# A change to a kernel

A Trainium2 kernel in Tile. Each change is traced through the code before it is run; then its result is given, and at the end why.

## The inputs

From the reference program:

~~~python
D_MODEL = 1024
BATCH = 1
SEQ = 1024
DEPTH = 1
N_MIXERS = 2
N_ATTN_LAYERS = (DEPTH + N_MIXERS - 1) // N_MIXERS
N_FOURIER_LAYERS = DEPTH // N_MIXERS
N_DIFF_HEADS = 8
DIFF_HEAD_DIM = D_MODEL // N_DIFF_HEADS // 2
DIFF_V_DIM = 2 * DIFF_HEAD_DIM
Q_BLOCK = 128
N_FOURIER_GROUPS = 4
FOURIER_GROUP_DIM = D_MODEL // N_FOURIER_GROUPS
N_EXPERT_GROUPS = 4
EXPERTS_PER_GROUP = 4
N_EXPERTS = N_EXPERT_GROUPS * EXPERTS_PER_GROUP
EXPERT_TOP_K = 2
D_EXPERT = D_MODEL // 2
N_ADA = 6
ADA_INIT_SCALE = 0.5
EPS = 1e-6
kernel_name = "hybrid_diffattn_fnet_hmoe_adaln"
_drawn_inputs = setup_inputs
def setup_inputs(seed: int = 0) -> dict:
    key = jax.random.key(seed)
    ks = jax.random.split(key, 24)
    D = D_MODEL
    def nrm(k, shape, scale):
        return jax.random.normal(k, shape, jnp.float32) * scale
    return {
        "x": nrm(ks[0], (BATCH, SEQ, D), 1.0),
        "c": nrm(ks[1], (BATCH, D), 1.0),
        "ada_w": nrm(ks[2], (DEPTH, D, N_ADA * D), ADA_INIT_SCALE * D ** -0.5),
        "ada_b": nrm(ks[3], (DEPTH, N_ADA * D), 0.02),
        "norm_mix": 1.0 + nrm(ks[4], (DEPTH, D), 0.02),
        "norm_ffn": 1.0 + nrm(ks[5], (DEPTH, D), 0.02),
        "attn_w_in": nrm(ks[6], (N_ATTN_LAYERS, D, 3 * D), D ** -0.5),
        "attn_lam_q1": nrm(ks[7], (N_ATTN_LAYERS, DIFF_HEAD_DIM), 0.1),
        "attn_lam_k1": nrm(ks[8], (N_ATTN_LAYERS, DIFF_HEAD_DIM), 0.1),
        "attn_lam_q2": nrm(ks[9], (N_ATTN_LAYERS, DIFF_HEAD_DIM), 0.1),
        "attn_lam_k2": nrm(ks[10], (N_ATTN_LAYERS, DIFF_HEAD_DIM), 0.1),
        "attn_subln": 1.0 + nrm(ks[11], (N_ATTN_LAYERS, DIFF_V_DIM), 0.02),
        "attn_w_out": nrm(ks[12], (N_ATTN_LAYERS, N_DIFF_HEADS * DIFF_V_DIM, D), (N_DIFF_HEADS * DIFF_V_DIM) ** -0.5),
        "fourier_w_in": nrm(ks[13], (N_FOURIER_LAYERS, D, D), D ** -0.5),
        "fourier_w_out": nrm(ks[14], (N_FOURIER_LAYERS, D, D), D ** -0.5),
        "router_group_w": nrm(ks[15], (DEPTH, D, N_EXPERT_GROUPS), D ** -0.5),
        "router_group_b": nrm(ks[16], (DEPTH, N_EXPERT_GROUPS), 0.01),
        "router_expert_w": nrm(ks[17], (DEPTH, D, N_EXPERT_GROUPS, EXPERTS_PER_GROUP), D ** -0.5),
        "router_expert_b": nrm(ks[18], (DEPTH, N_EXPERT_GROUPS, EXPERTS_PER_GROUP), 0.01),
        "expert_w_gate": nrm(ks[19], (DEPTH, N_EXPERTS, D, D_EXPERT), D ** -0.5),
        "expert_w_up": nrm(ks[20], (DEPTH, N_EXPERTS, D, D_EXPERT), D ** -0.5),
        "expert_w_down": nrm(ks[21], (DEPTH, N_EXPERTS, D_EXPERT, D), D_EXPERT ** -0.5),
        "norm_final": 1.0 + nrm(ks[22], (D,), 0.02),
    }
def setup_inputs(seed=0):
    import zlib
    import numpy as np
    out = dict(_drawn_inputs(seed))
    spreads = {}
    factors = {'norm_mix': 8.0,
     'norm_ffn': 5.288,
     'attn_lam_q1': 41.56,
     'attn_lam_k1': 60.744,
     'attn_lam_q2': 8.0,
     'attn_lam_k2': 8.0,
     'attn_subln': 7.882,
     'router_group_b': 8.0,
     'router_expert_b': 8.0,
     'norm_final': 8.038}
    for name, (base, spread) in spreads.items():
        noise = np.random.default_rng([zlib.crc32(name.encode()), seed]).standard_normal(out[name].shape)
        drawn = base * np.exp(spread * noise) if base else spread * noise
        out[name] = __import__('jax').numpy.asarray(drawn.astype(out[name].dtype))
    for name, factor in factors.items():
        out[name] = (out[name] * factor).astype(out[name].dtype)
    return out
~~~

## The kernel

This version passes the check below. Parts that the changes do not touch are left out, as marked.

~~~python
import concourse.bass as bass
import concourse.tile as tile
from concourse import mybir
F32 = mybir.dt.float32
F32R = mybir.dt.float32r
BF = mybir.dt.bfloat16
F16 = mybir.dt.float16
I32 = mybir.dt.int32
AF = mybir.ActivationFunctionType
OP = mybir.AluOpType
AX = mybir.AxisListType
PSUM = bass.MemoryType.PSUM
DRAM = bass.MemoryType.DRAM
P = 128
S = 1024
D = 1024
KT = D // P
TB = S // P
H = 8
DH = 64
G = 4
E = 4
NE = G * E
# ... lines 24 to 27 left out
def f(ap):
    return ap.bitcast(F32)
def build(tc, x, c, ada_w, ada_b, norm_mix, norm_ffn, w_in, lq1, lk1, lq2, lk2, subln, w_out,
# ... lines 31 to 34 left out
    ada_w = ada_w[0]
# ... lines 36 to 39 left out
    const = tc.alloc_tile_pool(name="const", bufs=1)
    dram = tc.alloc_tile_pool(name="dram", bufs=1, space=DRAM)
    od = dram.tile([H, P, S], F32, name="od")
# ... lines 43 to 55 left out
    hpool = tc.alloc_tile_pool(name="hT", bufs=1)
    hH = [hpool.tile([P, S], F32R, name="hH%d" % k) for k in range(KT)]
    hL = [hpool.tile([P, S], F32R, name="hL%d" % k) for k in range(KT)]
    wpool = tc.alloc_tile_pool(name="w", bufs=2)
    WB = 2
    negd_pool = tc.alloc_tile_pool(name="negd", bufs=1)
# ... lines 62 to 65 left out
    ps = tc.alloc_tile_pool(name="ps", bufs=1, space=PSUM)
    st = tc.alloc_tile_pool(name="start", bufs=1)
    def ps_s():
        return ps.tile([P, S], F32, name="S", bufs=2)
    def ps_mm():
        return ps.tile([P, 512], F32, name="mm", bufs=2)
    def ps_tp():
        return ps.tile([P, 4, P], F32, name="tp")
    def ps_av():
        return ps.tile([P, 512], F32, name="av")
    LD = 16
    def ld_tile():
        return st.tile([P, D], F32, name="ld", bufs=LD)
    crow = st.tile([8, P], F32, name="crow")
    nc.sync.dma_start(crow, c.rearrange("b (k p) -> (b k) p", p=P))
    xb = []
    for t in range(TB):
        xt = ld_tile()
        nc.sync.dma_start(xt, x[t * P:(t + 1) * P])
        xb.append(xt)
    rows = st.tile([32, P], F32, name="rows")
# ... lines 87 to 91 left out
    KQ = KT // NQ
    adv = ada_w[:, 0:2 * D].rearrange("(k p) (j n) -> p k j n", p=P, j=2)
# ... lines 94 to 101 left out
    Q, K, V = {}, {}, {}
    WS = {}
    def load_raw_w(h, m, raw=None):
        if raw is None:
            raw = wpool.tile([P, KT, P], F32, name="wraw", bufs=2)
# ... lines 107 to 109 left out
    def split_w(h, m, raw, pool=None, eng=nc.gpsimd):
        nb = 1 if pool else 2
        wh = (pool or wpool).tile([P, KT, P], F32R, name="wh", bufs=nb)
        wl = (pool or wpool).tile([P, KT, P], F32R, name="wl", bufs=nb)
        nc.scalar.copy(wh, raw)
        eng.tensor_tensor(wl, raw, f(wh), op=OP.subtract)
        WS[h, m] = (wh, wl)
# ... lines 117 to 121 left out
    idn = st.tile([P, P], F32, name="idn")
# ... lines 123 to 128 left out
    condc = const.tile([P, KT], F32, name="condc")
    cond = st.tile([P, KT], F32, name="cond")
# ... lines 131 to 134 left out
    xT = st.tile([P, KT, S], F32, name="xT")
    ss = st.tile([P, TB], F32, name="ss")
    rst = st.tile([P, TB], F32, name="rst")
    def square(t):
        nc.scalar.activation(ps_s(), xb[t], AF.Square, accum_out=ss[:, t:t + 1])
    def macc_step(qt, k):
        a = aw[qt, k]
        if k == 0:
            MA[qt] = st.tile([P, 2, QC], F32, name="macc", bufs=1)
            nc.vector.tensor_scalar(MA[qt], a, condc[:, 0:1], None, op0=OP.mult)
        else:
            nc.vector.scalar_tensor_tensor(MA[qt], a, condc[:, k:k + 1], MA[qt], op0=OP.mult, op1=OP.add)
    MA = {}
    pc = ps_av()
# ... lines 149 to 151 left out
    nc.scalar.activation(cond, cols[:, 0:8], AF.Exp, scale=-1.0)
    nc.vector.tensor_scalar(cond, cond, 1.0, None, op0=OP.add)
    nc.vector.reciprocal(cond, cond)
    nc.vector.tensor_tensor(condc, cond, cols[:, 0:8], op=OP.mult)
    nc.vector.scalar_tensor_tensor(negd, negd, -1.0, negd, op0=OP.mult, op1=OP.min)
    late = []
    for t in range(TB):
# ... lines 159 to 161 left out
        nc.scalar.activation(r, ss[:, t:t + 1], AF.Ln, scale=1.0 / D, bias=epst)
        nc.scalar.activation(r, r, AF.Exp, scale=-0.5)
        nc.gpsimd.tensor_scalar(xb[t], xb[t], r, 1.0, op0=OP.mult, op1=OP.mult)
        for kk in range(2):
            if t % 2 == 0:
                pt = ps_mm().rearrange("p (a b) -> p a b", b=P)
            else:
                pt = ps_tp() if kk == 0 else ps_av().rearrange("p (a b) -> p a b", b=P)
            for i in range(4):
                k = kk * 4 + i
                nc.tensor.transpose(pt[:, i], xb[t][:, k * P:(k + 1) * P], ident)
            dst = xT[:, kk * 4:kk * 4 + 4, t * P:(t + 1) * P]
            if t >= 6 and kk == 1:
                late.append((dst, pt))
            else:
                nc.vector.tensor_copy(dst, pt)
        if t == 3:
            pc = ps_av()
            nc.tensor.transpose(pc[:, 0:25], rows[0:25], ident[0:25, 0:25])
            nc.vector.tensor_copy(cols[:, 8:33], pc[:, 0:25])
    while late:
        nc.scalar.copy(*late.pop())
# ... lines 184 to 188 left out
    def mod_quarter(qt):
        pm = ps_av()
# ... lines 191 to 194 left out
        r = slice(qt * KQ, (qt + 1) * KQ)
        nc.vector.tensor_tensor(shcol[:, r], pm[:, 0:KQ], cols[:, 16 + qt * KQ:16 + (qt + 1) * KQ], op=OP.add)
        nc.vector.tensor_tensor(scol[:, r], pm[:, KQ:2 * KQ], cols[:, 24 + qt * KQ:24 + (qt + 1) * KQ], op=OP.add)
        nc.vector.scalar_tensor_tensor(scol[:, r], scol[:, r], 1.0, cols[:, 8 + qt * KQ:8 + (qt + 1) * KQ],
                                       op0=OP.add, op1=OP.mult)
        ks = range(qt * KQ, (qt + 1) * KQ)
        for k in ks:
            nc.scalar.activation(hH[k], xT[:, k], AF.Identity, scale=scol[:, k:k + 1], bias=shcol[:, k:k + 1])
            x2[k] = ld_tile()
            nc.gpsimd.tensor_scalar(x2[k], xT[:, k], scol[:, k:k + 1], shcol[:, k:k + 1],
                                    op0=OP.mult, op1=OP.add)
        for k in range(KT if qt + 1 < NQ else 0):
            macc_step(qt + 1, k)
        for k in ks:
            eng = nc.gpsimd if k < 2 * KQ + 1 else nc.vector
            eng.tensor_tensor(hL[k], x2[k], f(hH[k]), op=OP.subtract)
    def chain_mm(pq, h, m, ch, k):
        wh, wl = WS[h, m]
        n = slice(ch * 512, (ch + 1) * 512)
        for i, (w, t) in enumerate(((wh, hH), (wh, hL), (wl, hH))):
            nc.tensor.matmul(pq, w[:, k], t[k][:, n], start=(k == 0 and i == 0), stop=(k == KT - 1 and i == 2))
            yield
    def quarter_chains(qt, ms, at=None):
        for k in range(qt * KQ, (qt + 1) * KQ):
            if at and k == qt * KQ + 1:
                at()
            for i in range(3):
                for m, ch in ms:
                    wh, wl = WS[0, m]
                    w, t = ((wh, hH), (wl, hH), (wh, hL))[i]
                    nc.tensor.matmul(chains[m, ch], w[:, k], t[k][:, ch * 512:(ch + 1) * 512],
                                     start=(k == 0 and i == 0), stop=(k == KT - 1 and i == 2))
    kp, qp = ps_s(), ps_s()
    chains = {(1, 0): kp[:, 0:512], (1, 1): kp[:, 512:1024], (0, 0): qp[:, 0:512], (2, 0): ps_mm(), (2, 1): ps_mm()}
# ... lines 229 to 231 left out
    split_w(0, 2, wr[2], st, nc.vector)
# ... lines 233 to 240 left out
    lamv = st.tile([P, 4, DH], F32, name="lamv")
    for i, a in enumerate((lq1, lk1, lq2, lk2)):
        nc.sync.dma_start(lamv[:, i], bcast(a))
    lsum = st.tile([P, 2], F32, name="lsum")
    for i in range(2):
        lj = st.tile([P, DH], F32, name="lj")
        nc.vector.tensor_tensor(lj, lamv[:, 2 * i], lamv[:, 2 * i + 1], op=OP.mult)
        nc.vector.tensor_reduce(lsum[:, i:i + 1], lj, axis=AX.X, op=OP.add)
    nc.scalar.activation(lsum, lsum, AF.Exp)
    nc.vector.tensor_tensor(nlam, lsum[:, 1:2], lsum[:, 0:1], op=OP.subtract)
    nc.vector.tensor_scalar(nlam, nlam, LAM_INIT, None, op0=OP.subtract)
    zr = st.tile([P, 256], F32, name="zr")
# ... lines 253 to 256 left out
    st.release()
    at = tc.alloc_tile_pool(name="attn", bufs=1, reuse_waits="tile")
    at2 = tc.alloc_tile_pool(name="attn2", bufs=1, side="right", reuse_waits="tile")
    def evac_q(h, ch, pq):
        sc = DH ** -0.5 * 2.0 ** (h + 1)
        a = at.tile([P, 2, 512], F32R, name="Q", bufs=3)
        nc.scalar.activation(a[0:64, 0], pq[0:64], AF.Copy, scale=sc)
        nc.scalar.activation(a[64:128, 1], pq[64:128], AF.Copy, scale=sc)
        nc.vector.scalar_tensor_tensor(a[64:128, 0], pq[0:64], sc, f(a[0:64, 0]), op0=OP.mult, op1=OP.subtract)
        nc.vector.scalar_tensor_tensor(a[0:64, 1], pq[64:128], sc, f(a[64:128, 1]), op0=OP.mult, op1=OP.subtract)
        Q[h, ch] = a
    def evac_k(h, ch, pk):
        if ch == 0:
            K[h, 0] = at.tile([P, 3, S], F32R, name="K", bufs=2)
        b = K[h, ch] = K[h, 0]
        n = slice(ch * 512, (ch + 1) * 512)
        nc.scalar.copy(b[:, 0, n], pk)
        if h == 0:
            nc.scalar.copy(b[64:128, 1, n], pk[0:64])
            nc.scalar.copy(b[0:64, 2, n], pk[64:128])
        nc.vector.tensor_tensor(b[0:64, 1, n], pk[0:64], f(b[0:64, 0, n]), op=OP.subtract)
        nc.vector.tensor_tensor(b[64:128, 2, n], pk[64:128], f(b[64:128, 0, n]), op=OP.subtract)
        if h:
            nc.gpsimd.tensor_copy(b[64:128, 1, n], f(b[0:64, 0, n]))
            nc.gpsimd.tensor_copy(b[0:64, 2, n], f(b[64:128, 0, n]))
    def evac_v(h, ch, pv):
        vt = at2.tile([P, 512], F32, name="vt", tag="macc2") if (h, ch) == (H - 1, 1) else at.tile([P, 512], F32, name="vt")
# ... lines 284 to 293 stand in the diff
        V[h, ch] = v
# ... lines 295 to 301 stand in the diff
        yield
        load_split(h, 0)
        for ch in range(2):
            pq = yield from mm_gen(h, 1, ch)
            evac_k(h, ch, pq)
        pq = yield from mm_gen(h, 0, 0)
        evac_q(h, 0, pq)
        load_split(h, 2)
        pq = yield from mm_gen(h, 2, 0)
        vt = evac_v(h, 0, pq)
        pq = ps_mm()
        if h == H - 1:
            qq = ps_mm()
            for k in range(KT):
                yield from chain_mm(pq, h, 2, 1, k)
                yield from chain_mm(qq, h, 0, 1, k)
# ... lines 318 to 325 stand in the diff
            return
        for k in range(KT):
            if k == 4:
                yield from finish_v(h, 0, vt)
            yield from chain_mm(pq, h, 2, 1, k)
        vt = evac_v(h, 1, pq)
        pq = ps_mm()
        for k in range(KT):
            if k == 4:
                yield from finish_v(h, 1, vt)
            yield from chain_mm(pq, h, 0, 1, k)
# ... lines 337 to 342 stand in the diff
                next(fill_q[0][1])
                n -= 1
            except StopIteration:
                fill_q.pop(0)
    def until(d, key):
        while key not in d:
            fill(1)
    def qk(h, qb):
        ch, qo = divmod(qb, 4)
        until(K, (h, 1))
        until(Q, (h, ch))
        a = Q[h, ch]
        b = K[h, 1]
        q = slice(qo * P, (qo + 1) * P)
        slope = 2.0 ** -(h + 1)
        es, rs = [], []
        sps = [ps_s(), ps_s()]
        for m in range(2):
            for kc in range(2):
                n = slice(kc * 512, (kc + 1) * 512)
                nc.tensor.matmul(sps[m][:, n], a[:, m, q], b[:, 1 + m, n], start=True, stop=False)
        for kc in range(2):
            for m in range(2):
                n = slice(kc * 512, (kc + 1) * 512)
                r = slice(64 * m, 64 * m + 64)
                nc.tensor.matmul(sps[m][:, n], a[r, m, q], b[r, 0, n], start=False, stop=True)
        for m in range(2):
            e = at2.tile([P, S], F32, name="E", bufs=4)
            mn = at2.tile([P, 1], F32, name="mn", bufs=4)
            w0 = 896 - P * qb
            nc.vector.tensor_tensor_reduce(out=e, in0=sps[m], in1=negd[:, w0:w0 + S], op0=OP.add, op1=OP.min,
                                           scale=-slope, scalar=3.0e38, accum_out=mn)
            sm = at2.tile([P, 1], F32, name="sm", bufs=4)
            nc.scalar.activation(e, e, AF.Exp, bias=mn, scale=-1.0, accum_out=sm)
            r = at2.tile([P, 1], F32, name="r", bufs=4)
            nc.vector.reciprocal(r, sm)
# ... lines 379 to 385 stand in the diff
    AT = {}
    def tr(h, qb, a, kk):
        if qb % 2 == 0 and kk == 0:
            AT[h, qb // 2] = (at2.tile([P, KT, 256], F32R, name="aH", bufs=2),
                              at2.tile([P, KT, 256], F32R, name="aL", bufs=2))
        th, tl = AT[h, qb // 2]
        q = slice((qb % 2) * P, (qb % 2) * P + P)
        pt = ps_tp()
        for i in range(4):
            k = kk * 4 + i
            nc.tensor.transpose(pt[:, i], a[:, k * P:(k + 1) * P], ident)
        with tc.high_priority(offset=60):
            nc.scalar.copy(th[:, kk * 4:kk * 4 + 4, q], pt)
            nc.vector.tensor_tensor(tl[:, kk * 4:kk * 4 + 4, q], pt, f(th[:, kk * 4:kk * 4 + 4, q]), op=OP.subtract)
    def av(h, qp):
        until(V, (h, 0))
        until(V, (h, 1))
        th, tl = AT[h, qp]
        po = ps_av()
        o = po[:, 0:256]
        for k in range(KT):
            v = V[h, k // 4]
            vk = slice((k % 4) * P, (k % 4) * P + P)
            nc.tensor.matmul(o, v[:, 0, vk], th[:, k], start=(k == 0), stop=False)
            nc.tensor.matmul(o, v[:, 0, vk], tl[:, k], start=False, stop=False)
            nc.tensor.matmul(o, v[:, 1, vk], th[:, k], start=False, stop=(k == KT - 1))
# ... lines 412 to 417 stand in the diff
        nc.tensor.matmul(ms, onesm, sq, start=True, stop=True)
        nc.scalar.activation(sq, ms, AF.Ln, bias=epst)
# ... lines 420 to 444 stand in the diff
            nc.sync.dma_start(modd[j // 2:j // 2 + 1, (j % 2) * 512:(j % 2) * 512 + 512], bb)
    A = {}
    q1 = ps_av()
    for k in range(KT):
        for _ in chain_mm(q1, 0, 0, 1, k):
            pass
    evac_k(0, 0, chains[1, 0])
    evac_k(0, 1, chains[1, 1])
    evac_q(0, 0, chains[0, 0])
    gens = {1: qkv_gen(1)}
    next(gens[1])
    v0 = [evac_v(0, ch, chains[2, ch]) for ch in range(2)]
    A[0, 0] = qk(0, 0)
    for ch in range(2):
        for _ in finish_v(0, ch, v0[ch]):
            pass
    evac_q(0, 1, q1)
    start_order.__exit__(None, None, None)
    tc.no_sync_barrier()
    def post_consts():
        cst = at.tile([P, 3, D], F32, name="K", bufs=2)
        g1b, sh2b, s2b = (cst[:, i] for i in range(3))
        nfb = at.tile([P, D], F32, name="V", bufs=4)
        nc.sync.dma_start(g1b, bcast(modd[0:1]))
# ... lines 469 to 490 stand in the diff
        for i, h in enumerate(range(H)[hs]):
            WR[h] = raw[:, i]
    def split_wo(h):
        for i, n in enumerate(("hH%d", "hL%d")):
            WO[i].append(hpool.tile([P, D], F32R, name="wo", tag=n % h))
        if h in WRAW:
            load_wo(slice(h, h + 1), wpool.tile([P, 1, D], F32, name="wraw", bufs=2))
        if h == H - 1:
            for i in range(2):
                r = slice(i * 512, (i + 1) * 512)
                a = at2.tile([P, 512], F32, name="aw2", bufs=2)
                nc.sync.dma_start(a, w_out[:, h, r])
                nc.scalar.copy(WO[0][h][:, r], a)
# ... lines 504 to 528 stand in the diff
            for h in hs:
                for s, (w, wt) in enumerate(((oH, WO[0]), (oH, WO[1]), (oL, WO[0]))):
                    nc.tensor.matmul(py, w[:, h], wt[h][:, ns], start=(h == 0 and s == 0), stop=(h == H - 1 and s == 2))
                    yield
        def chunk(t, n, py=None):
            ns = slice(n * 512, (n + 1) * 512)
            if py is None:
                py = ps_mm()
                yield from sums(t, n, py, range(H))
            a, xt, sq, rst = st[t][2:6]
            nc.vector.tensor_tensor(a[:, ns], py, g1b[:, ns], op=OP.mult)
            nc.vector.tensor_tensor(xt[:, ns], xt[:, ns], a[:, ns], op=OP.add)
            nc.vector.tensor_tensor(a[:, ns], xt[:, ns], s2b[:, ns], op=OP.mult)
            nc.scalar.activation(py, xt[:, ns], AF.Square, accum_out=sq[:, n:n + 1])
            if n == 0:
                nc.scalar.activation(sq[:, 0:1], sq[:, 0:1], AF.Identity, scale=1.0 / D, bias=epst)
            else:
                nc.scalar.activation(rst, sq[:, 1:2], AF.Ln, scale=1.0 / D, bias=sq[:, 0:1])
                nc.scalar.activation(rst, rst, AF.Exp, scale=-0.5)
                nc.sync.dma_start(accd[t * P:(t + 1) * P], xt)
        def trans(t, kk, pt=None):
            a = st[t][2]
            if kk == 0:
                st[t].append(at.tile([P, KT, P], F32, name="Q", bufs=3))
            h2T = st[t][6]
            if pt is None:
                pt = ps_tp() if kk == 0 else ps_av().rearrange("p (a b) -> p a b", b=P)
            for i in range(4):
                k = kk * 4 + i
                nc.tensor.transpose(pt[:, i], a[:, k * P:(k + 1) * P], ident)
                yield
            nc.scalar.copy(h2T[:, kk * 4:kk * 4 + 4], pt)
        def write_h2(t):
            a, rst = st[t][2], st[t][5]
            nc.vector.scalar_tensor_tensor(a, a, rst, sh2b, op0=OP.mult, op1=OP.add)
            nc.sync.dma_start(h2d[t * P:(t + 1) * P], a)
        def router(t, ks, pl):
            h2T = st[t][6]
            for k in ks:
                nc.tensor.matmul(pl, h2T[:, k], wr20[:, k], start=(k == 0), stop=(k == KT - 1))
                yield
            if k == KT - 1:
# ... lines 571 to 607 stand in the diff
        write_h2(t - 1)
        c1 = chunk(t, 1)
        for _ in range(12):
            next(c1)
        yield from trans(t, 0, ps_s()[:, 0:512].rearrange("p (a b) -> p a b", b=P))
        yield from router(t - 1, range(KT), pl_tp())
        for _ in c1:
            yield
        pl = ps_s()[:, 0:20]
        yield from router(t, range(4), pl)
        yield from trans(t, 1)
        yield from router(t, range(4, KT), pl)
        a = st[t][2]
        nc.scalar.activation(a, a, AF.Copy, scale=st[t][5])
        nc.gpsimd.tensor_tensor(a, a, sh2b, op=OP.add)
        nc.sync.dma_start(h2d[t * P:(t + 1) * P], a)
        last_order.__exit__(None, None, None)
    wr20 = negd_pool.tile([P, KT, 20], F32, name="wr20")
    nc.sync.dma_start(wr20[:, :, 0:4], rgw[0].rearrange("(k p) g -> p k g", p=P))
    nc.sync.dma_start(wr20[:, :, 4:20], rew[0].rearrange("(k p) g e -> p k (g e)", p=P))
    br20 = negd_pool.tile([P, 20], F32, name="br20")
    nc.sync.dma_start(br20[:, 0:4], bcast(rgb))
# ... lines 630 to 660 stand in the diff
    NP = 12
    NSLOT = 14
    HP = 100
    NRAW = 12
    NRAW1 = 8
    NEARLY = 3
    CNT = 62
    XPH = (74, 86)
    SMM = 80
    OH = 40
    NARM = 2
    GAT = 198
# ... lines 673 to 675 left out
    def raw_tile():
        pool, nb = (mwr, NRAW1) if nrt[0] % NRAW < NRAW1 else (mw, NRAW - NRAW1)
        nrt[0] += 1
        return pool.tile([P, 1024], F32, name="wraw", bufs=nb)
    def load_raw(e, i):
        raw = raw_tile()
        if i < 8:
            src = (wg if i % 2 == 0 else wu)[0, e].rearrange("(k p) n -> p k n", p=P)
            hf, kk = i // 4, (i // 2) % 2
            nc.sync.dma_start(raw.rearrange("p (k n) -> p k n", k=4),
                              src[:, kk * 4:kk * 4 + 4, hf * 256:hf * 256 + 256])
# ... lines 687 to 694 left out
    def slots_to(n):
        while nheld[0] < n:
            WP[divmod(nheld[0], NP)] = slot_tiles()
            nheld[0] += 1
    def split_hi(e, i):
        slots_to(e * NP + i + 1)
        nc.scalar.copy(WP[e, i][0], RAW[e, i])
    def split_lo(e, i, eng=None):
        high, low = WP[e, i]
        eng = eng or (nc.gpsimd if i in PLO else nc.vector)
        eng.tensor_tensor(low, RAW[e, i], f(high), op=OP.subtract)
# ... lines 706 to 709 left out
    def raw_to(n):
        while nraw[0] < min(n, NE * NP):
            load_raw(*divmod(nraw[0], NP))
            nraw[0] += 1
    def split_to(n):
        while nsplit[0] < min(n, NE * NP):
            split_piece(*divmod(nsplit[0], NP))
            split_done(1)
    def split_done(n):
        nsplit[0] += n
        raw_to(nsplit[0] + NRAW)
    PLO = (8, 11)
    EVAC = 52
    N0 = 20
    SPL = [(0, split_hi, 4), (0, split_lo, 4), (0, split_hi, 5), (0, split_lo, 5), (2, split_hi, 6), (3, split_hi, 7),
           (30, split_lo, 6), (48, split_hi, 8), (48, split_lo, 8), (50, split_lo, 7), (50, split_hi, 10), (50, split_lo, 10),
           (69, split_hi, 9), (70, split_lo, 9), (72, split_hi, 11), (80, split_lo, 11)]
    now[0] = 64
    fill(6)
    norm_pend = av(*pend)
    fill(12)
    av_norm(*norm_pend)
    at2.release()
    mwr = tc.alloc_tile_pool(name="moewr", bufs=1, side="right", reuse_waits="tile")
    raw_to(NRAW1)
    for i in range(NEARLY):
        split_hi(0, i)
        split_lo(0, i, nc.gpsimd)
    nsplit[0] = NEARLY
    fill(1 << 30)
    at.release()
    ps.release()
    negd_pool.release()
    wpool.release()
    hpool.release()
    mp = tc.alloc_tile_pool(name="moe", bufs=1, reuse_waits="tile")
    mps = tc.alloc_tile_pool(name="moep", bufs=1, space=PSUM, reuse_waits="tile")
# ... lines 747 to 814 left out
    oG = next(fm)
    ge = rtile("ge", TB, 4)
    v.tensor_tensor(ge, gl, gmax[:, :, None].to_broadcast([P, TB, 4]), op=OP.subtract)
    nc.scalar.activation(ge, ge, AF.Exp)
    next(fm)
    next(fm)
# ... lines 821 to 824 left out
    es = rtile("es", TB, E)
    v.tensor_reduce(es, t16.rearrange("p t g e -> p t e g"), axis=AX.X, op=OP.add)
    v.tensor_reduce(gw, ge, axis=AX.X, op=OP.add)
    fm = first_max("o1", es, m1)
    o1 = next(fm)
    v.reciprocal(gw, gw)
    next(fm)
    next(fm)
    lim = rtile("lim", TB, E)
    v.tensor_scalar(lim, o1, 0.5, -3.0e38, op0=OP.subtract, op1=OP.mult)
    v.tensor_tensor(es, es, lim, op=OP.min)
    fm = first_max("o2", es, m2)
    o2 = next(fm)
    v.tensor_tensor(d2, m2, m1, op=OP.subtract)
    nc.scalar.activation(d2, d2, AF.Exp)
    next(fm)
    v.memset(ob, 1.0)
    next(fm)
    t4 = rtile("t4", TB, E)
    v.tensor_tensor(t4, o1, o2, op=OP.add)
    v.tensor_scalar(w1, d2, 1.0, None, op0=OP.add)
# ... lines 846 to 857 left out
    v.scalar_tensor_tensor(pos1, ppos, 1.0, mkb, op0=OP.add, op1=OP.mult)
# ... lines 859 to 864 left out
    def gate_parts():
# ... lines 866 to 868 left out
        v.tensor_tensor(ew, ew, t4, op=OP.add)
        v.tensor_tensor(gates, oGb, ew[:, :, None, :].to_broadcast([P, TB, G, E]), op=OP.mult)
        for i in range(3):
            v.tensor_copy(aux[:, :, :, 3 + i], gr)
            if i < 2:
                v.tensor_tensor(gr, gr, aux[:, :, :, 3 + i], op=OP.subtract)
    def slots(e, nb, base=None):
# ... lines 876 to 878 left out
        else:
            oh = mp.tile([P, TB, n], BF, name="ohl", tag="hs")
# ... lines 881 to 883 left out
        else:
            for t in range(TB):
                v.tensor_scalar(oh[:, t, :n], io1[:, :n], base, pos1[:, t, e:e + 1], op0=OP.add, op1=OP.is_equal)
        return oh
    def slots_mm(e, nb, oh):
# ... lines 889 to 895 left out
        if nb == 2:
            g.memset(ax[M2:, 1], 0.0)
            nc.scalar.copy(ax[:M2, 1], pi[:M2, 1])
        nc.scalar.copy(ax[:, 0], pi[:, 0])
        tt = mp.tile([P, 2, 4], F32, name="tt", bufs=4)
        idx = mp.tile([P, 2], I32, name="ix", bufs=4)
        g.tensor_scalar(tt[:, :nb, 0], ax[:, :nb, 2], njn, pj, op0=OP.mult, op1=OP.add)
        g.tensor_tensor(tt[:, :nb, 1], ax[:, :nb, 0], ax[:, :nb, 1], op=OP.add)
        g.tensor_tensor(tt[:, :nb, 2], tt[:, :nb, 0], tt[:, :nb, 1], op=OP.add)
        g.tensor_copy(idx[:, :nb], tt[:, :nb, 2])
        g.tensor_tensor(tt[:, :nb, 2], ax[:, :nb, 3], ax[:, :nb, 4], op=OP.add)
        g.tensor_tensor(tt[:, :nb, 3], tt[:, :nb, 2], ax[:, :nb, 5], op=OP.add)
# ... lines 908 to 915 left out
    def xpose(xg, XT=None):
        if XT is None:
            XT = mp.tile([P, 2, KT, P], F32R, name="XT", bufs=2)
        for kk in range(2):
            pt = mps.tile([P, 4, P], F32, name="xt", bufs=2)
            for i in range(4):
                k = kk * 4 + i
                nc.tensor.transpose(pt[:, i], xg[:, k * P:(k + 1) * P], ident)
                yield
            r = slice(kk * 4, kk * 4 + 4)
            with tc.high_priority(offset=HP):
                nc.scalar.copy(XT[:, 0, r], pt)
                v.tensor_tensor(XT[:, 1, r], pt, f(XT[:, 0, r]), op=OP.subtract)
        return XT
    def small_pe(xg):
        pt = mps.tile([P, KT, M2], F32, name="xt", bufs=2)
        for k in range(KT):
            nc.tensor.transpose(pt[:, k], xg[:M2, k * P:(k + 1) * P], ident[:M2, :M2])
        return pt
    def small_evac(pt, XT):
        for k in range(0, KT, 4):
            nc.scalar.copy(XT[:, 0, k:k + 4, 0:M2], pt[:, k:k + 4])
            v.tensor_tensor(XT[:, 0, k:k + 4, M2:], pt[:, k:k + 4], f(XT[:, 0, k:k + 4, 0:M2]), op=OP.subtract)
    def run(g):
        try:
            while True:
                next(g)
# ... lines 943 to 945 left out
    nfin, jk, XC = ([None] for _ in range(3))
# ... lines 947 to 953 left out
    def rstd_of(ss, R=P):
        nc.gpsimd.tensor_scalar(ss[:, 0:1], ss[:, 0:1], 1.0 / D, EPS, op0=OP.mult, op1=OP.add)
# ... lines 956 to 961 left out
    def rstds(i, j):
        nc.gpsimd.tensor_scalar(SS[:, 0, i:j], SS[:, 0, i:j], 1.0 / D, EPS, op0=OP.mult, op1=OP.add)
        nc.gpsimd.tensor_tensor(SS[:, 1, i:j], SS[:, 0, i:j], mhalf.to_broadcast([P, j - i]), op=OP.pow)
    def finish15(ix, py, yo, xc):
        sq = ss_tile()
        for i in range(2):
            h = slice(i * 512, (i + 1) * 512)
            v.tensor_tensor(yo[:, h], py[i], g2b[:, h], op=OP.mult)
            v.tensor_tensor(xc[:, h], xc[:, h], yo[:, h], op=OP.add)
            nc.scalar.activation(py[i], xc[:, h], AF.Square, accum_out=sq[:, i:i + 1])
            if i == 0:
                nc.scalar.activation(sq[:, 0:1], sq[:, 0:1], AF.Identity, scale=1.0 / D, bias=epst)
        v.tensor_tensor(yo, xc, nfin[0], op=OP.mult)
        r = sq[:, 1:2]
        nc.scalar.activation(r, r, AF.Ln, scale=1.0 / D, bias=sq[:, 0:1])
        nc.scalar.activation(r, r, AF.Exp, scale=-0.5)
        nc.scalar.activation(yo[:, 0:512], yo[:, 0:512], AF.Copy, scale=r)
# ... lines 979 to 1001 left out
    def gate(pg, g, R, lo=None):
        sl = mp.tile([P, 256], F32, name="sl")
        if R == M2:
            lo = lo[:R].rearrange("p (i n) -> p i n", i=2)
            nc.scalar.copy(lo, pg[R:])
            v.tensor_tensor(lo, lo, pg[:R], op=OP.add)
# ... lines 1008 to 1011 left out
    def hid(sl, R, name="hid", bufs=2):
        ph = mps.tile([P, 2, P], F32, name="tp")
# ... lines 1014 to 1017 left out
        nc.scalar.copy(hi, ph[:, :, :R])
        v.tensor_tensor(lo, ph[:, :, :R], f(hi), op=OP.subtract)
        return hT
    def down(e, py, hf, hT, R, ns=(0, 1)):
        terms = [(i, xi, wi) for i in range(2) for xi, wi in TERMS[R]]
        terms.sort(key=lambda t: t[1])
        for n in ns:
            for j, (i, xi, wi) in enumerate(terms):
                yield
                nc.tensor.matmul(py[n], hT[:, xi, i], WP[e, 8 + hf * 2 + i][wi][:, n * 512:(n + 1) * 512],
                                 start=(hf == 0 and j == 0), stop=(hf == 1 and j == len(terms) - 1), skip_group_check=True)
    def take(g, n):
        for _ in range(n):
            next(g, None)
    def fold(py, yo, n):
        r = slice(n * 512, (n + 1) * 512)
        nc.scalar.copy(yo[:M2, r], py[n][M2:])
        v.tensor_tensor(yo[:M2, r], yo[:M2, r], py[n][:M2], op=OP.add)
    def scatter_add(ix, yo):
        nc.gpsimd.indirect_dma_start(out=accd, out_offset=bass.IndirectOffsetOnAxis(ap=ix, axis=0),
                                     in_=yo, in_offset=None, compute_op=OP.add)
# ... lines 1039 to 1042 left out
    def over_finish(e, ix, R, xc, yo):
        if e < NE - 1:
            scatter_add(ix[:R], yo[:R])
        if e >= NE - 2:
            xc, yo = xc[:R], yo[:R]
            v.tensor_tensor(xc, xc, yo, op=OP.add)
# ... lines 1049 to 1053 left out
    def over_block(e, XT, ix, g, R, lo=None):
# ... lines 1055 to 1057 left out
        py = [mps.tile([P, 512], F32, name="py%d" % n, tag="xt", bufs=2) for n in range(2)]
        for hf in range(2):
            sl = gate(run(gu(e, XT, hf, R, ("gu", "idx")[hf])), g, R, lo[:, hf * 512:(hf + 1) * 512] if R == M2 else None)
            run(down(e, py, hf, hid(sl, R, "hs", 1), R))
        for n in range(2):
            r = slice(n * 512, (n + 1) * 512)
            if R == M2:
                fold(py, yo, n)
                v.tensor_tensor(yo[:R, r], yo[:R, r], g2b[:R, r], op=OP.mult)
            else:
                v.tensor_tensor(yo[:, r], py[n], g2b[:, r], op=OP.mult)
        over_finish(e, ix, R, xc, yo)
    def over_loop(e, XT, n):
        tc.no_sync_barrier()
        with tc.If(n > P + M2):
            v.memset(bs, float(P + M2))
            with tc.For_i(P + M2, n, P):
# ... lines 1075 to 1078 left out
                v.tensor_scalar(bs, bs, float(P), None, op0=OP.add)
    def block(e, XT, idx, tt, hooks):
        count = [0]
        ix = idx[:, 0:1]
        last = e == NE - 1
        hooks = sorted(hooks, key=lambda hk: hk[0])
        py = [mps.tile([P, 512], F32, name="py%d" % i) for i in range(2)]
        def upto(c):
            while hooks and hooks[0][0] <= c:
                hooks.pop(0)[1]()
        def go(g, n=1 << 30):
            try:
                for _ in range(n):
                    next(g)
# ... lines 1093 to 1101 left out
        if last:
            s1 = gate(pg1, tt[:, 0, 3:4], P)
            go(down(e, py, 0, h0, P))
# ... lines 1105 to 1107 left out
            run(down(e, py, 1, h1, P))
            finish15(ix, py, mp.tile([P, D], F32, name="yo"), XC[0])
# ... lines 1110 to 1112 left out
        nx = [divmod(j, NP) for j in range(nsplit[0], nsplit[0] + (0 if last else NARM))]
# ... lines 1114 to 1119 left out
        with tc.If(n > P) as arm:
            pt = small_pe(XG[e, 1])
            g = tt[:, 1, 3:4]
            xs = XG[e, 1]
            if last:
                small_evac(pt, XT)
                over_block(e, XT, idx[:, 1:2], g, M2, xs)
            else:
                oyo = mp.tile([P, D], F32, name="yo") if e < NE - 2 else xs
                s1 = gate(pg1, tt[:, 0, 3:4], P)
                small_evac(pt, XT)
                d = down(e, py, 0, h0, P)
# ... lines 1132 to 1139 left out
                u0 = hid(t0, M2, "hs", 1)
                t1 = gate(run(g1), g, M2, xs[:, 512:1024])
                d = down(e, py, 1, h1, P)
                run(down(e, spy, 0, u0, M2))
                take(d, 4)
                u1 = hid(t1, M2, "hs", 1)
# ... lines 1146 to 1154 left out
        if last:
            return
        with arm.Else():
            s1 = gate(pg1, tt[:, 0, 3:4], P)
            d = down(e, py, 0, h0, P)
# ... lines 1160 to 1163 left out
            run(down(e, py, 1, h1, P))
# ... lines 1165 to 1170 left out
        def evac():
            yo = mp.tile([P, D], F32, name="yo")
            v.tensor_tensor(yo[:, 0:512], py[0], g2b[:, 0:512], op=OP.mult)
# ... lines 1174 to 1197 left out
    XG = {(0, 0): gather(ns[0][0], 0, "xa"), (0, 1): gather(ns[0][0], 1, "xb")}
# ... lines 1199 to 1204 left out
    XT = run(xpose(XG[0, 0]))
# ... lines 1206 to 1210 left out
    for e in range(NE):
# ... lines 1212 to 1245 left out
        if e + 1 < NE:
# ... lines 1247 to 1249 left out
            XT = xp[0]
# ... lines 1251 to 1261 left out
def kernel(**inputs):
# ... lines 1263 to 1267 left out
    for name in _INS:
        a = np.ascontiguousarray(inputs[name])
        arrays["in_" + name] = a
        args.append(nc.dram_tensor("in_" + name, a.shape, mybir.dt.from_np(a.dtype), kind="ExternalInput").ap())
# ... lines 1272 to 1276 left out
~~~

## The check

Each version is built for the chip and then run in the instruction-level simulator with its race detector on. The run must end, and the outputs must be finite and agree with the reference within bounds. A version can fail by a data race, a semaphore race, a deadlock, NaN or inf, wrong values, a read of memory that it has not written, or a refusal by the build. The simulator fills memory that was never written with NaN and refuses most reads of bytes that still belong to an earlier tile. Tile gives a tile its slot at its first write; tiles of one tag take their slots in the order in which the code first writes them, while other ready work may be reordered; a deadlock over slots is found when the kernel is built.

## Change 1, to the kernel above

~~~diff
--- before.py
+++ after.py
@@ -284,10 +284,12 @@
         nc.scalar.copy(vt, pv)
         return vt
     def finish_v(h, ch, vt):
-        pt = ps_mm()
+        end = (h, ch) == (H - 1, 1)
+        pt = ps_tp().rearrange("p a b -> p (a b)") if end else ps_mm()
         for i in range(4):
             nc.tensor.transpose(pt[:, i * P:(i + 1) * P], vt[:, i * P:(i + 1) * P], ident)
-            yield
+            if not end:
+                yield
         v = at.tile([P, 2, 512], F32R, name="V", bufs=4)
         nc.scalar.copy(v[:, 0], pt)
         nc.vector.tensor_tensor(v[:, 1], pt, f(v[:, 0]), op=OP.subtract)
@@ -295,7 +297,9 @@
     def mm_gen(h, m, ch):
         pq = ps_mm()
         for k in range(KT):
+            free[0] = k in FK
             yield from chain_mm(pq, h, m, ch, k)
+        free[0] = False
         return pq
     def qkv_gen(h):
         load_split(h, 1)
@@ -318,8 +322,9 @@
                 split_wo(k)
                 if k == 1:
                     load_wo(slice(2, 5), at.tile([P, 3, D], F32, name="K", bufs=2))
-            vt = [vt, evac_v(h, 1, pq)]
-            evac_q(h, 1, qq)
+            with tc.high_priority(offset=EVP):
+                vt = [vt, evac_v(h, 1, pq)]
+                evac_q(h, 1, qq)
             yield
             for ch in range(2):
                 yield from finish_v(h, ch, vt[ch])
@@ -337,6 +342,12 @@
         evac_q(h, 1, pq)
     fill_q = []
     now = [0]
+    NF, LO, HI = (4, 51, 58)
+    F1 = 4
+    FK = (3, 4, 5)
+    EVP = 60
+    GT = 0
+    PS = range(0)
     def fill(n):
         while n > 0 and fill_q and fill_q[0][0] <= now[0]:
             try:
@@ -379,7 +390,10 @@
             es.append(e)
             rs.append(r)
         r2 = at2.tile([P, 1], F32, name="r2", bufs=4)
-        nc.scalar.activation(es[0], es[0], AF.Copy, scale=rs[0])
+        if h * 8 + qb in PS:
+            nc.gpsimd.tensor_scalar(es[0], es[0], rs[0], 1.0, op0=OP.mult, op1=OP.mult)
+        else:
+            nc.scalar.activation(es[0], es[0], AF.Copy, scale=rs[0])
         nc.vector.tensor_tensor(r2, rs[1], nlam, op=OP.mult)
         nc.vector.scalar_tensor_tensor(es[0], es[1], r2, es[0], op0=OP.mult, op1=OP.add)
         return es[0]
@@ -412,6 +426,7 @@
         sq = at2.tile([P, 256], F32, name="sq", bufs=2)
         nc.scalar.activation(sq, o, AF.Square)
         return h, qp, po, sq
+    ON = []
     def av_norm(h, qp, po, sq):
         o = po[:, 0:256]
         ms = po[:, 256:512]
@@ -420,25 +435,31 @@
         nc.scalar.activation(sq, sq, AF.Exp, scale=-0.5)
         on = at2.tile([P, 256], F32, name="on", bufs=2)
         nc.vector.scalar_tensor_tensor(on, o, gcol, sq, op0=OP.mult, op1=OP.mult)
-        nc.sync.dma_start(od[h, :, qp * 256:(qp + 1) * 256], on)
+        if (h, qp) == (H - 1, 0):
+            ON.append(on)
+        else:
+            nc.sync.dma_start(od[h, :, qp * 256:(qp + 1) * 256], on)
+    free, ready = [False], [False]
     def mod_gen():
         for j in range(8):
             c0 = 2 * D + j * 512
             acc = at2.tile([P, 512], F32, name="macc2")
             aws = []
             for k in range(KT):
-                a = at2.tile([P, 512], F32, name="aw2", bufs=2)
-                nc.sync.dma_start(a, ada_w[k * P:(k + 1) * P, c0:c0 + 512])
+                while len(aws) < min(k + 2, KT):
+                    a = at2.tile([P, 512], F32, name="aw2", bufs=2)
+                    nc.sync.dma_start(a, ada_w[len(aws) * P:(len(aws) + 1) * P, c0:c0 + 512])
+                    aws.append(a)
                 if k == 0:
-                    nc.vector.tensor_scalar(acc, a, condc[:, 0:1], None, op0=OP.mult)
+                    nc.vector.tensor_scalar(acc, aws[k], condc[:, 0:1], None, op0=OP.mult)
                 else:
-                    nc.vector.scalar_tensor_tensor(acc, a, condc[:, k:k + 1], acc, op0=OP.mult, op1=OP.add)
+                    nc.vector.scalar_tensor_tensor(acc, aws[k], condc[:, k:k + 1], acc, op0=OP.mult, op1=OP.add)
                 last = now[0]
-                yield
-            while now[0] == last:
+                ready[0] = k == KT - 1
                 yield
             bb = at2.tile([1, 512], F32, name="bb", tag="aw2", bufs=2)
             nc.sync.dma_start(bb, ada_b[:, c0:c0 + 512])
+            ready[0] = False
             pr = ps_mm()
             nc.tensor.matmul(pr, ones, acc, start=True, stop=True)
             nc.vector.tensor_tensor(bb, pr[0:1], bb, op=OP.add)
@@ -469,22 +490,25 @@
         nc.sync.dma_start(sh2b, bcast(modd[1:2]))
         nc.sync.dma_start(s2b, bcast(modd[2:3]))
         nc.sync.dma_start(nfb, bcast(norm_ffn))
-        nc.vector.scalar_tensor_tensor(s2b, s2b, 1.0, nfb, op0=OP.add, op1=OP.mult)
-        return g1b, sh2b, s2b
-    def router_bias():
         shc = at2.tile([P, KT], F32, name="shc", tag="sq", bufs=2)
         nc.sync.dma_start(shc, modd[1:2].rearrange("b (k p) -> p (b k)", p=P))
+        return g1b, sh2b, s2b, nfb, shc
+    def router_bias(shc):
         sw = at2.tile([P, KT, 20], F32, name="sw", tag="on", bufs=2)
         nc.vector.tensor_tensor(sw, wr20, shc[:, :, None].to_broadcast([P, KT, 20]), op=OP.mult)
+        for _ in range(BW):
+            yield
         pb = ps_tp().rearrange("p a b -> p (a b)")[:, 0:20]
         for k in range(KT):
             nc.tensor.matmul(pb, ones, sw[:, k], start=(k == 0), stop=(k == KT - 1))
         yield
         nc.vector.tensor_tensor(br20, br20, pb, op=OP.add)
     WO = ([], [])
-    OE = nc.gpsimd
+    BW = 1
     WRAW = (0, 1, 5, 6)
-    WLE = [nc.gpsimd] * H
+    WLD = ()
+    OLD = (0,)
+    WT = 3
     WR = {}
     def load_wo(hs, raw):
         nc.sync.dma_start(raw, w_out[:, hs])
@@ -504,25 +528,28 @@
                 nc.gpsimd.tensor_tensor(WO[1][h][:, r], a, f(WO[0][h][:, r]), op=OP.subtract)
             return
         nc.scalar.copy(WO[0][h], WR[h])
-        WLE[h].tensor_tensor(WO[1][h], WR[h], f(WO[0][h]), op=OP.subtract)
-    def post_gen(cst):
-        g1b, sh2b, s2b = cst
+        (nc.vector if h in WLD else nc.gpsimd).tensor_tensor(WO[1][h], WR[h], f(WO[0][h]), op=OP.subtract)
+    def post_gen():
         st = {}
         def load(t, part=2):
             tk = slice(t * P, (t + 1) * P)
             odt = od.rearrange("h p t -> p h t")[:, :, tk]
-            if part != 1:
-                st[t] = [wpool.tile([P, H, P], F32R, name=n, bufs=2) for n in ("wh", "wl")]
-                st[t, 0] = wpool.tile([P, H, P], F32, name="wraw", bufs=2)
-            hs = (slice(0, H - 1), slice(H - 1, H), slice(0, H))[part]
-            orw = st[t, 0][:, hs]
+            if part == 1:
+                on = ON[0][:, t * P:(t + 1) * P]
+                oH, oL = (o[:, H - 1] for o in st[t][:2])
+                nc.scalar.copy(oH, on)
+                nc.vector.tensor_tensor(oL, on, f(oH), op=OP.subtract)
+                return
+            st[t] = [wpool.tile([P, H, P], F32R, name=n, bufs=2) for n in ("wh", "wl")]
+            hs = slice(0, H if part else H - 1)
+            orw = wpool.tile([P, H, P], F32, name="wraw", bufs=2)[:, hs]
             oH, oL = (o[:, hs] for o in st[t][:2])
             nc.sync.dma_start(orw, odt[:, hs])
             nc.scalar.copy(oH, orw)
-            OE.tensor_tensor(oL, orw, f(oH), op=OP.subtract)
-        def wait_for(t):
-            while now[0] < 7 * 8 + 2 * (t // 2) + 4 and now[0] < 64:
-                yield
+            (nc.vector if t in OLD else nc.gpsimd).tensor_tensor(oL, orw, f(oH), op=OP.subtract)
+        load(0, 0)
+        load(1, 0)
+        g1b, sh2b, s2b, nfb, shc = post_consts()
         def sums(t, n, py, hs):
             oH, oL = st[t][:2]
             ns = slice(n * 512, (n + 1) * 512)
@@ -571,37 +598,47 @@
                 nc.vector.scalar_tensor_tensor(L[:, t], pl, st[t][5], br20, op0=OP.mult, op1=OP.add)
         def pl_tp():
             return ps_tp().rearrange("p a b -> p (a b)")[:, 0:20]
-        load(0, 0)
-        load(1, 0)
+        def load_next(t):
+            if t < TB and t not in st and now[0] >= min(7 * 8 + 2 * (t // 2) + 4, 64):
+                load(t)
+        def first():
+            py = [ps_mm(), ps_mm()]
+            yield from sums(0, 0, py[0], range(H - 1))
+            nc.vector.scalar_tensor_tensor(s2b, s2b, 1.0, nfb, op0=OP.add, op1=OP.mult)
+            yield from router_bias(shc)
+            yield from sums(0, 1, py[1], range(H - 1))
+            while not ON:
+                yield
+            load(0, 1)
+            load(1, 1)
+            for n in range(2):
+                yield from sums(0, n, py[n], (H - 1,))
+                yield from chunk(0, n, py[n])
+        def block(t):
+            if t == 0:
+                yield from first()
+                return
+            yield from chunk(t, 0)
+            yield from trans(t - 1, 0)
+            yield from trans(t - 1, 1)
+            if t < TB - 1:
+                yield from chunk(t, 1)
+                yield from router(t - 1, range(KT), pl_tp())
+                write_h2(t - 1)
         for t in range(TB):
-            if 0 < t < TB - 1:
-                yield from wait_for(t + 1)
-                load(t + 1)
+            while t not in st:
+                load_next(t)
+                if t not in st:
+                    yield
             tg, nb = ("V", 4) if t % 2 else ("Q", 3)
             xt = at.tile([P, D], F32, name="xt", tag="V", bufs=4)
             nc.sync.dma_start(xt, x[t * P:(t + 1) * P])
             st[t] += [at.tile([P, D], F32, name="hrow", tag=tg, bufs=nb), xt,
                       const.tile([P, 2], F32, name="s2", bufs=2), const.tile([P, 1], F32, name="r2", bufs=2)]
-            if t == 0:
-                py = [ps_mm(), ps_mm()]
-                for n in range(2):
-                    yield from sums(t, n, py[n], range(H - 1))
-                    if n == 0:
-                        yield from router_bias()
-                yield from wait_for(1)
-                load(0, 1)
-                load(1, 1)
-                for n in range(2):
-                    yield from sums(t, n, py[n], (H - 1,))
-                    yield from chunk(t, n, py[n])
-            else:
-                yield from chunk(t, 0)
-                yield from trans(t - 1, 0)
-                yield from trans(t - 1, 1)
-                if t < TB - 1:
-                    yield from chunk(t, 1)
-                    yield from router(t - 1, range(KT), pl_tp())
-                    write_h2(t - 1)
+            for _ in block(t):
+                if t:
+                    load_next(t + 1)
+                yield
         t = TB - 1
         last_order = tc.manual_schedule(engines={mybir.EngineType.Activation, mybir.EngineType.DVE})
         last_order.__enter__()
@@ -630,31 +667,39 @@
     nc.sync.dma_start(br20[:, 4:20], bcast(reb.rearrange("b g e -> b (g e)")))
     seq = [(h, qb) for h in range(H) for qb in range(8)]
     for h in range(1, H):
-        fill_q.append(((h - 1) * 8 + (h > 1), gens.get(h) or qkv_gen(h)))
+        fill_q.append(((h - 1) * 8 + (GT if h > 1 else 0), gens.get(h) or qkv_gen(h)))
     mods = mod_gen()
+    MR = (2,)
     pend = None
     norm_pend = None
+    def pieces(n):
+        for _ in range(n):
+            fill(1)
+            if ready[0] and free[0]:
+                next(mods, None)
     for i, (h, qb) in enumerate(seq):
         now[0] = i
         if h == H - 1 and qb == 0:
-            fill_q.append((7 * 8, post_gen(post_consts())))
+            fill_q.append((7 * 8, post_gen()))
         if i + 1 < len(seq):
             A[seq[i + 1]] = qk(*seq[i + 1])
-        fill(4)
+        steps = MR[i % len(MR)] if i >= 2 else 0
+        n = NF if LO <= i < HI else 5
+        pieces(F1 if n == 5 else n)
         tr(h, qb, A[h, qb], 0)
         if norm_pend:
             av_norm(*norm_pend)
             norm_pend = None
-        fill(5)
+        pieces(n)
         if pend:
             norm_pend = av(*pend)
             pend = None
-        fill(5)
+        pieces(n)
         tr(h, qb, A[h, qb], 1)
-        fill(5)
-        if i >= 2:
-            for _ in range(2 if i % 2 == 0 else 1):
-                next(mods, None)
+        pieces(n)
+        while steps and not ready[0]:
+            steps -= 1
+            next(mods, None)
         if qb % 2 == 1:
             pend = (h, qb // 2)
     WP = {}
~~~

### Trace

1. Hunks in order.
- `finish_v`: V(7,1) goes through the single "tp" PSUM slot, without yields.
- `mm_gen`: sets `free[0]` for k in 3..5.
- `qkv_gen`: the last evacuations get high priority.
- New constants; `PS = range(0)`, with a gpsimd branch in `qk`.
- `av_norm`: (7,0) stays in SBUF in `ON`.
- `mod_gen`: prefetches one "aw2" tile; `ready[0]` replaces a wait.
- `post_consts`/`router_bias`: `shc` ("sq") is loaded early; `s2b` is updated later.
- `post_gen`: loads first, then constants; part 1 takes `ON`; `load_next` replaces `wait_for`.
- Main loop: `pieces`, F1=4, n=4 for i in 51..57, `GT = 0`, `MR = (2,)`.

2. Names. `free` and `ready` are set before `A = {}`; `FK`, `EVP` and `ON` are set in `build` before any generator reads them (the early `next(gens[1])` stops at the first yield, before `mm_gen`). `PS` is empty, so the gpsimd branch never runs. In `post_gen`, `g1b … shc` are bound before `first` or `chunk` runs. The names `load` and `block` there are local.

3. Pieces per head. For h=2..6: 1 + 4·24 + 28 + 28 = 153 yields; h=1 has 152 left. At 4+5+5+5 = 19 per i, i=0..7 gives 152, so h=1 ends on the first call of i=8, and `GT = 0` lets h=2 start there. Drift is one piece per head, so h=7 starts at i=48 after 5 pieces. Its count is 52 after i=50, then 68, 84, 100, 116, 132, 148 after i=56. Its length is 1+96+48+1+4 = 150, so it ends on the third piece of i=57, and `post_gen` starts in that call (56 <= 57).

4. Is `modd` complete when `post_consts` reads it at i=57? Steps are two per i from i=2: k=7 and `ready` come at the end of i=5. `free` is true only at chain pieces 10..18 of each `mm_gen`; i=6 and 7 lie in the V1/Q1 loops, so j=0 finishes at i=8. That same `next` runs k=0 of j=1; 2+2+2+1 steps reach k=7 at i=11, and the V0 window (chain pieces 82..90) falls in i=12. The period is 4: j=1..7 finish at 12, 16, 20, 24, 28, 32, 36. All eight DMAs to `modd` are emitted well before 57. Afterwards `next(mods, None)` is harmless.

5. `pr = ps_mm()` inside an open chain: "mm" has two slots. In a `free` window one `pq` is open, and the earlier tile was evacuated by `evac_k` or `evac_q` already emitted. `finish_v` tiles appear only where `free` is False. Two slots suffice.

6. `mod_gen` prefetch, "aw2" with two slots. k=0 allocates rows 0,1; k=1 allocates row 2 after row 0's reader; k=7 allocates none. `bb` takes row 6's slot, the next j's row 0 takes row 7's, and row 1 takes `bb`'s after its DMA out. Each waits only on instructions emitted earlier. The DMA index `len(aws)` is read before the append, so row and tile agree.

7. Slots in the h=7 tail. `load_wo(slice(2, 5), …"K")` runs on piece 110, in i=54 (pieces 101..116), after `qk(6,7)` at the head of i=54, the last reader of K(6). At i=57, `cst` takes the slot of that raw tile, read by `split_wo(2..4)`. `nfb` ("V", 4) follows V(7,1) and needs V(6,0), last read by `av(6,3)` in i=56: emitted. `xt` takes V(6,1). `hrow` of t=0 takes Q(6,1), dead since i=54. V(7,1)'s four transposes and both evacuations are emitted in one go, so "tp" cannot be split there.

8. `shc` holds a "sq" slot from i=57. sq(6,3) is in the other; its `av_norm` comes later in i=57, so sq(7,0) at i=58 reuses it. `post_gen` pieces: 14 in i=57; 33 after i=58. `sums` takes 21, so piece 22 (i=58) emits the `sw` multiply and frees `shc` before sq(7,1) at i=60. `sw` takes an "on" slot (160 of 256 floats), freed by the `pb` matmuls of piece 23. No "tp" user lies between piece 23 and the `br20` add at piece 24: only `av` does, and that uses "av".

9. `ON`: does it hold on(7,0) too long, or get read before it is written? pend (7,0) is set at i=57, `av` at i=58, `av_norm` at i=59 after its first group. `first` reaches `while not ON` at about piece 45, the third group of i=59, so `load(0,1)` and `load(1,1)` follow the write. on(7,1) at i=61 uses `sw`'s slot; on(7,2) at i=63 finds one free. Columns `t*P` for t=0,1 lie inside 256. Tokens 0..255 of `od[7]` are no longer written; part 0 reads `slice(0, 7)`, and full loads start at t=2, token 256. No printed line reads the gap.

10. `load_next` and later `od` writes. t=2,3 need now >= 62; `av_norm(7,1)` is emitted at i=61. t=4,5 need 64; (7,2) is emitted at i=63. t=6,7 need 64, but (7,3) is emitted only after `fill(6)` and `fill(12)`. Pieces after i=63: 52 after i=59, then 71, 90, 109, 128; plus 18 gives 146. Block 0 ends at 50, block 1 at 114, block 2 at 178. So before `av_norm(*norm_pend)` only block 2 is reached, loading t=3. Closed. "wh"/"wl": load(t+1) in block t reuses the t-1 tile, whose `sums` are all emitted.

11. Open single-slot PSUM tiles. Piece 75 (i=61, first group) writes the first transpose of `trans(0, 0)` in "tp", then `tr(7,5,0)` asks for "tp". Is that a cycle? The other three transposes need only `hrow` 0 and `ident`, the copy needs a "Q" slot (Q(7,0), last read by `qk(7,3)` at i=58), and none depends on the blocked `tr`. Ready work may be reordered past it. Likewise pl (pieces 107..114) spans `tr(7,7,0)`: its operands are all earlier.

12. The tail: pieces 143..146 are `trans(1, 1)` in "av", while `po` of `av(7,3)` is held and its `av_norm` is emitted afterwards. The transposes wait for `po`; the `ms` matmul and later norm operations need only `sq` and `po`, already slotted. `last_order` opens later. No cycle.

13. Operands. The "tp" view is [128,512], 2 KiB, one bank, which the Trainium skill's PSUM page gives as the limit for a matmul output. Scalar and Vector read it; GpSimd touches no PSUM in the new lines, as that page demands. `on` and `orw` are SBUF. No tag grows. `st[t, 0]` and `wait_for` lose their printed users along with their definitions.

14. Weighing. Numerically every value is formed from the same operands. The riskiest new accesses are the `ON` reads, closed by `while not ON`, and the slot overlaps of steps 11 and 12, which have no circular wait. No fault was found; the remaining risk is in scheduling around single-slot tags. The forecast is a pass.

Verdict before the run: it passes the check (chance of passing: 85 in 100).

### Result

The version deadlocked.

~~~text
DeadlockException: Deadlock detected!
Tile tp_6253 (needed by I-6254, InstMatmult from kernel.py::410) is waiting for a slot of tag 'tp' (without tag= or offset=, a tile's tag is its name) of pool 'ps' (bufs=1); all of that tag's slots are held by tp_6251.
Tile xt_6417 (needed by I-6418, InstDMACopy from kernel.py::635) is waiting for a slot of tag 'V' of pool 'attn' (bufs=4); all of that tag's slots are held by V_5863, V_5871, hrow_6118, xt_6116.
If the tiles on a line above must be live at the same time, raise bufs= for their tag or give some of them another tag.
  line 1318, in kernel: with tile.TileContext(nc) as tc:
~~~

## Trying a fix

The first line of the message is the pair that step 11 cleared: line 410 is the transpose in `tr`, and `tp_6251` has one instruction before `tp_6253`. At i=61, 71 + 4 = 75 pieces end on the first transpose of `trans(0, 0)`. Its other three stand behind the blocked `tr` on TensorE, so "tp" is never freed. `xt_6417` is t=2's, waiting for `chunk(1, 1)` to free `xt_6116`: a consequence. The changed `post_gen` schedule set this off. A single-slot tile must be emitted whole; yields afterwards keep the counts. `router`, pieces 107..114, splits at 113 likewise. Pieces 143..146 put `trans(1, 1)` before `av_norm`'s `ms` matmul, which must free "av": the last `fill` must stop at 142.

~~~diff
--- before.py
+++ after.py
@@ -584,6 +584,7 @@
                 k = kk * 4 + i
                 nc.tensor.transpose(pt[:, i], a[:, k * P:(k + 1) * P], ident)
+            nc.scalar.copy(h2T[:, kk * 4:kk * 4 + 4], pt)
+            for _ in range(4):
                 yield
-            nc.scalar.copy(h2T[:, kk * 4:kk * 4 + 4], pt)
         def write_h2(t):
             a, rst = st[t][2], st[t][5]
@@ -594,7 +595,8 @@
             for k in ks:
                 nc.tensor.matmul(pl, h2T[:, k], wr20[:, k], start=(k == 0), stop=(k == KT - 1))
-                yield
             if k == KT - 1:
                 nc.vector.scalar_tensor_tensor(L[:, t], pl, st[t][5], br20, op0=OP.mult, op1=OP.add)
+            for _ in ks:
+                yield
         def pl_tp():
             return ps_tp().rearrange("p a b -> p (a b)")[:, 0:20]
@@ -773,5 +775,5 @@
     fill(6)
     norm_pend = av(*pend)
-    fill(12)
+    fill(8)
     av_norm(*norm_pend)
     at2.release()
~~~

All writers and the reader of each "tp" tile now precede the next `tr`, and 134 + 8 = 142 leaves `trans(1, 1)` until after `av_norm`. Piece counts, operands and tile sizes stay the same; the order inside `post_gen` does too. The remaining risk is a slot wait hidden behind the first deadlock, in the "V" or "Q" tiles or the left-out expert code after the attention. The counted releases there come earlier, so a pass is likelier than not. Chance of passing: 77 in 100.

The patched version passed the check.

The pass confirms that the three hunks together clear the deadlock; it was not run on a chip. The patch cures the fault, giving up piecewise interleaving in `trans` and `router`, and four pieces before `av_norm`. No run tested the `router` or `fill(8)` hunk alone. "must be emitted whole" is too strong: `pb` in `router_bias` is still read after a `yield`, and by count no `tr` falls in between. "the last `fill`" is false: `fill(1 << 30)` follows.

## Why change 1 failed

The deadlock shows the deciding rule: a tile whose tag has no free slot waits until a holder's last use has finished, and where `tc.manual_schedule` fixes an engine's order, as `pe_order` does for TensorE here, nothing that this last use needs may stand behind the waiting instruction on that engine. In the passing kernel `yield from wait_for(t + 1)` held block 1 until i=62. By count the four transposes and copy then fell between `tr(7, 7, 0)` and `tr(7, 7, 1)`.

On a chip. The build stops while the instructions are being ordered, so no program exists and nothing reaches a chip.

The trace in hindsight. Step 11 found the exact pair, at the right piece, and closed it with "Ready work may be reordered past it." That took TensorE to be free to reorder, which `pe_order` (`tc.manual_schedule` on TensorE) rules out, and named nothing that forces the remaining transposes and the copy ahead of the blocked `tr`. Its sentence on `pl` closed a second "tp" split in the same way, and step 14 repeated that these overlaps have no circular wait. The text that shows the risk is `yield` inside the transpose loop, with `nc.scalar.copy` after it, and `tr` taking `ps_tp()` between pieces.

Step 12 closed the "av" overlap by the same kind of argument. That is a separate risk, not run on its own; the patched version ends the `fill` before `trans(1, 1)` is reached. Step 13 noted that `wait_for` disappeared but only checked its users. It missed that the call had also delayed block 1, which kept the split clear of `tr`. The piece counts in steps 3 and 10 agree with the message's ids.

To carry over. When a generator's pacing changes, check each tile whose first write and last use are separated by a `yield`: if other code can ask for its tag in between while all of that tag's slots are held, and `tc.manual_schedule` fixes the order of an engine that both use, do not count on reordering to finish a holder. When a wait is removed, ask which interleavings it had prevented.
